# A change to a kernel

A Trainium2 kernel in Tile. Each change is traced through the code before it is run; then its result is given, and at the end why.

## The inputs

From the reference program:

~~~python
D_MODEL = 1024
BATCH = 1
SEQ = 1024
DEPTH = 1
DEC_BATCH = 8
DEC_SEQ = 8
PAST_LEN = 4096
PAGE_SIZE = 128
CONV_CH = D_MODEL
CONV_WIDTH = 31
N_SLOTS = 8
HEAD_DIM = 64
GROUPS = ((128, 1), (512, 4), (2048, 16))
N_GROUPS = len(GROUPS)
ATT_W = N_SLOTS * HEAD_DIM
QKV_W = N_GROUPS * ATT_W
Q_BLK = 128
ALPHA = (2.0 * DEPTH) ** 0.25
BETA = (8.0 * DEPTH) ** -0.25
LN_EPS = 1e-5
SPLITS = (CONV_CH, CONV_CH, CONV_CH, QKV_W, QKV_W, QKV_W, ATT_W, D_MODEL, D_MODEL)
IN_W = sum(SPLITS)
kernel_name = "gated_conformer_dilated_alibi_deepnorm_step"
_first_inputs = setup_inputs
_narrow_inputs = setup_inputs
~~~

The reference program's inputs, by name, type and shape:

~~~text
x_prompt: float32 [1, 1024, 1024]
x_sample: float32 [8, 8, 1024]
cache_kv_w128: float32 [8, 128, 2, 8, 64]
cache_kv_w512: float32 [8, 512, 2, 8, 64]
cache_kv_w2048: float32 [8, 2048, 2, 8, 64]
state_conv: float32 [8, 30, 1024]
w_in: float32 [1024, 10240]
b_in: float32 [10240]
conv_w: float32 [31, 1024]
conv_b: float32 [1024]
conv_ln_g: float32 [1024]
conv_ln_b: float32 [1024]
w_a: float32 [1024, 1024]
w_b: float32 [512, 1024]
w_out: float32 [1024, 1024]
ln_g: float32 [1024]
ln_b: float32 [1024]
~~~

## The kernel

This version passes the check below. Parts that the changes do not touch are left out, as marked.

~~~python
from contextlib import ExitStack
import numpy as np
import concourse.bass as bass
from concourse import mybir
from concourse._compat import with_exitstack
F32 = mybir.dt.float32
F32R = mybir.dt.float32r
AF = mybir.ActivationFunctionType
ALU = mybir.AluOpType
AX = mybir.AxisListType
PSUM = bass.MemoryType.PSUM
DRAM = bass.MemoryType.DRAM
P = 128
D = 1024
KT = D // P
NP_ = 1024
NS = 64
NT = NP_ + NS
CHUNKS = ((0, 384), (384, 352), (736, 352))
GROUPS = ((128, 1), (512, 4), (2048, 16))
ALPHA = 2.0 ** 0.25
EPS = 1e-5
NEG = -1e30
F_AVAL, F_AGATE, F_ZA, F_Q, F_K, F_V, F_ZB, F_GA, F_GB = 0, 8, 16, 24, 36, 48, 60, 64, 72
TCKW = {"schedule_with_timeline_sim": True}
HP = 1500
LP = -800
BURSTS = (((0, 1), (2, 3), (4, 5), (6, 7)), ((0, 1, 2, 3), (4, 5), (6, 7)), ((0, 1, 2, 3), (4, 5, 6, 7)))
SYNC = mybir.DependencyInfo(mybir.DependencyClass.Sync, mybir.DependencyReason.DATA)
V_SLOTS = (14, 15, 16, 17, 19, 21, 22, 23)
B_CONV = (2, 4, 6, 8, 11)
W_CONV = ((5,), (6,), (7,), ())
@with_exitstack
def trunk_kernel(ctx, tc, I, O):
    nc = tc.nc
    sync, act, dve, pool, pe = nc.sync, nc.scalar, nc.vector, nc.gpsimd, nc.tensor
    const = ctx.enter_context(tc.tile_pool(name="const", bufs=1))
    xs = ctx.enter_context(tc.tile_pool(name="xs", bufs=1))
    wp = ctx.enter_context(tc.tile_pool(name="wp", bufs=2))
    sp = ctx.enter_context(tc.tile_pool(name="sp", bufs=1))
    hp = ctx.enter_context(tc.tile_pool(name="hp", bufs=1))
    tiny = ctx.enter_context(tc.tile_pool(name="tiny", bufs=2))
    psm = ctx.enter_context(tc.tile_pool(name="psm", bufs=1, space=PSUM))
    dram = ctx.enter_context(tc.tile_pool(name="dram", bufs=1, space=DRAM))
    uid = [0]
    def nm(s):
        uid[0] += 1
        return f"{s}_{uid[0]}"
    def slot(i, shape, dt=F32, n="s"):
        return sp.tile(shape, dt, tag=f"S{i}", name=nm(n))
    def xslot(i, shape, dt=F32R, n="x"):
        return xs.tile(shape, dt, tag=f"X{i}", name=nm(n))
    def half(tag, shape, bufs, dt=F32):
        return hp.tile(shape, dt, tag=tag, bufs=bufs, name=nm(tag))
    def mm_ps():
        return psm.tile([P, 512], F32, tag="mm", bufs=3, name=nm("mm"))
    def s_ps():
        return psm.tile([P, 2, 512], F32, tag="S", bufs=1, name=nm("S"))
    def pt_ps():
        return psm.tile([P, 512], F32, tag="PT", bufs=2, name=nm("PT"))
    def o_ps():
        return psm.tile([P, 512], F32, tag="O", bufs=1, name=nm("O"))
    ones = const.tile([P, P], F32, name="ones")
    pool.memset(ones, 1.0 / D)
    warm = mm_ps()
    for i in range(9):
        pe.matmul(warm[:, :P], ones, ones, start=True, stop=True)
    raw_first = wp.tile([P, D], F32, tag="raw", name=nm("raw"))
    xraw = [[None] * KT for _ in CHUNKS]
    def x_load(ci, k0, kn, i):
        cn = CHUNKS[ci][1]
        t = slot(i, [P, kn, cn], n="xraw")
        sync.dma_start(out=t, in_=I[f"x{ci}"][:, k0:k0 + kn])
        for k in range(kn):
            xraw[ci][k0 + k] = t[:, k]
    for q in range(4):
        w = slice(q * 256, (q + 1) * 256)
        sync.dma_start(out=raw_first[:, w], in_=I["w_in"][F_Q][:, w])
        x_load(0, 2 * q, 2, 8 + q)
    raw_second = wp.tile([P, D], F32, tag="raw", name=nm("raw"))
    for q in range(2):
        w = slice(q * 512, (q + 1) * 512)
        sync.dma_start(out=raw_second[:, w], in_=I["w_in"][F_K][:, w])
    for ci, slots in ((1, (12, 13, 14)), (2, (15, 4, 5))):
        for j, i in enumerate(slots):
            x_load(ci, 3 * j, min(3, KT - 3 * j), i)
    xhi = [xslot(k, [P, NT]) for k in range(KT)]
    xlo = [xslot(8 + k, [P, NT]) for k in range(KT)]
    def split(dst_hi, dst_lo, src):
        h = act.activation(out=dst_hi, in_=src, func=AF.Copy)
        dve.tensor_tensor(out=dst_lo, in0=src, in1=dst_hi.bitcast(F32), op=ALU.subtract)
        return h
    def cload(name, shape):
        t = const.tile(shape, F32, name=nm(name))
        sync.dma_start(out=t, in_=I[name])
        return t
    def load_w(src, n, raw=None, parts=1):
        if raw is None:
            raw = wp.tile([P, D], F32, tag="raw", name=nm("raw"))
            sync.dma_start(out=raw[:, :n], in_=src)
        hi = wp.tile([P, D], F32R, tag="hi", name=nm("hi"))
        lo = wp.tile([P, D], F32R, tag="lo", name=nm("lo"))
        with tc.high_priority(HP):
            for i in range(0, n, n // parts):
                s = split(hi[:, i:i + n // parts], lo[:, i:i + n // parts], raw[:, i:i + n // parts])
            pace(s)
        return hi, lo
    copies = []
    for g, step in ((2, 255), (1, 252), (0, 120)):
        W = GROUPS[g][0]
        for b in range(8):
            for r in range(0, W - 8, step):
                copies.append((O[f"nb{g}"][b, r:r + step], I[f"cache{g}"][b, r + 8:r + 8 + step]))
    credit = [0.0, 0.0]
    def pace(ins):
        credit[0] += credit[1]
        while credit[0] >= 1.0 and copies:
            credit[0] -= 1.0
            dst, src = copies.pop(0)
            with tc.issue_after(ins.ins):
                act.dma_start(out=dst, in_=src)
    w0 = load_w(None, D, raw_first, parts=4)
    for ci, (c0, cn) in enumerate(CHUNKS):
        if ci == 1:
            w1 = load_w(None, D, raw_second, parts=2)
        for k in range(KT):
            split(xhi[k][:, c0:c0 + cn], xlo[k][:, c0:c0 + cn], xraw[ci][k])
    b_sb = cload("b_in", [P, 80])
    ident = cload("ident", [P, P])
# ... lines 130 to 135 left out
    eps = const.tile([P, 1], F32, name="eps")
    pool.memset(eps, EPS)
    bq8 = const.tile([P, 12], F32, name="bq8")
    dve.tensor_scalar(out=bq8, in0=b_sb[:, F_Q:F_Q + 12], scalar1=0.125, scalar2=None, op0=ALU.mult)
    done = [None]
    def proj_chunk(parts, c0, cn):
        ps = mm_ps()
        ops = []
        for hi, lo, xh, xl in parts:
            for k in range(len(xh)):
                w = slice(k * P, (k + 1) * P)
                x = slice(c0, c0 + cn)
                ops += [(hi[:, w], xh[k][:, x]), (hi[:, w], xl[k][:, x]), (lo[:, w], xh[k][:, x])]
        for i, (a, b) in enumerate(ops):
            done[0] = pe.matmul(ps[:, :cn], a, b, start=(i == 0), stop=(i == len(ops) - 1))
        return ps[:, :cn]
    def proj(parts, evac):
        for ci, (c0, cn) in enumerate(CHUNKS):
            evac(ci, c0, cn, proj_chunk(parts, c0, cn))
    def in_proj(f, evac, w=None):
        hi, lo = w or load_w(I["w_in"][f], D)
        proj([(hi, lo, xhi, xlo)], evac)
    def to_tile(dst, f, d, q=False):
        bias = bq8[:, f - F_Q:f - F_Q + 1] if q else b_sb[:, f:f + 1]
        def ev(ci, c0, cn, ps):
            n = min(cn, NP_ - c0)
            parts = [(dst[:, :NP_].rearrange("p (r i) -> p r i", r=d)[:, :, c0 // d:(c0 + n) // d],
                      ps[:, :n].rearrange("p (i r) -> p r i", r=d))]
            if d == 1:
                parts = [(dst[:, c0:c0 + cn], ps)]
            elif n < cn:
                parts.append((dst[:, NP_:], ps[:, n:]))
            for o, i in parts:
                act.activation(out=o, in_=i, func=AF.Identity, bias=bias, scale=0.125 if q else 1.0)
        return ev
    attn = [None] * 4
    keep = [slot(18, [P, NT], n="keep"), None, slot(20, [P, NT], n="keep")]
    qs = keep[0][:, :12 * NS].rearrange("p (g n) -> p g n", g=12)
    vn = [keep[2][:96, 512 * w:512 * w + 512] for w in range(2)]
    usv = []
    qkv_i = [0]
    rot = {}
    def rotate(key, slots):
        i = rot.get(key, 0)
        rot[key] = i + 1
        return slots[i % len(slots)]
    def qtiles(g):
        out = []
        for t in range(8):
            if g == 0:
                q = slice(t * P, (t + 1) * P)
                k = slice(max(t - 1, 0) * P, (t + 1) * P)
                out.append((q, k, 2 if t else 1, [t - 1, t] if t else [t]))
            elif g == 1:
                n, r = divmod(t, 4)
                q = slice(256 * r + P * n, 256 * r + P * (n + 1))
                k = slice(256 * r, 256 * r + P * (n + 1))
                out.append((q, k, 1 + n, [r, 4 + r] if n else [r]))
            else:
                q = slice(t * P, (t + 1) * P)
                out.append((q, q, 1, [t]))
        return out
    vd = dram.tile([3, NP_, 512], F32, name="vd")
    XP = None
    def project_v(g):
        nonlocal XP
        if XP is None:
            XP = slot(10, [P, KT, 2, NS], F32R, n="xp")
            for k in range(KT):
                pool.tensor_copy(out=XP[:, k, 0], in_=xhi[k][:, NP_:])
                pool.tensor_copy(out=XP[:, k, 1], in_=xlo[k][:, NP_:])
        wh, wl = [], []
        for i in range(4):
            raw = wp.tile([P, D], F32, tag="raw", name=nm("raw"))
            sync.dma_start(out=raw, in_=I["w_v"][g, :, i * D:(i + 1) * D])
            hi = slot(V_SLOTS[2 * i], [P, 2, 512], F32R, n="vhi")
            lo = slot(V_SLOTS[2 * i + 1], [P, 2, 512], F32R, n="vlo")
            with tc.high_priority(HP):
                s = split(hi.rearrange("p a b -> p (a b)"), lo.rearrange("p a b -> p (a b)"), raw)
                pace(s)
            wh += [hi[:, j] for j in range(2)]
            wl += [lo[:, j] for j in range(2)]
        vb = slot(11, [P, 512], n="vb")
        sync.dma_start(out=vb, in_=I["b_v"][g:g + 1].to_broadcast([P, 512]))
        n0 = NP_ - min(GROUPS[g][0], NP_)
        for t in range(9):
            ps = mm_ps()
            st = slot(rotate("vst", (12, 13)), [P, 512], n="vst")
            if t < 8:
                c = slice(t * P, (t + 1) * P)
                ops = []
                for k in range(KT):
                    ops += [(xhi[k][:, c], wh[k]), (xhi[k][:, c], wl[k]), (xlo[k][:, c], wh[k])]
                for i, (a, b) in enumerate(ops):
                    pe.matmul(ps, a, b, start=(i == 0), stop=(i == len(ops) - 1))
                dve.tensor_tensor(out=st, in0=ps, in1=vb, op=ALU.add)
                pool.dma_start(out=vd[g, c], in_=st)
                if t * P >= n0:
                    pool.dma_start(out=O[f"vt{g}"][t * P - n0:(t + 1) * P - n0], in_=st)
            else:
                ops = [(XP[:, k].rearrange("p a n -> p (a n)"), w[k]) for k in range(KT) for w in (wh, wl)]
                for i, (a, b) in enumerate(ops):
                    pe.matmul(ps, a, b, start=(i == 0), stop=(i == len(ops) - 1))
                act.activation(out=st[:NS], in_=ps[NS:], func=AF.Copy)
                dve.tensor_tensor(out=st[:NS], in0=ps[:NS], in1=st[:NS], op=ALU.add)
                dve.tensor_tensor(out=st[:NS], in0=st[:NS], in1=vb[:NS], op=ALU.add)
                for w in range(2):
                    pool.tensor_copy(out=vn[w][32 * g:32 * g + 32], in_=st[32 * w:32 * w + 32])
                pool.dma_start(out=O[f"vt{g}"][NP_ - n0:], in_=st[:NS])
    def load_v(f, g):
        vt = slot(rotate("vt", (6, 7)), [P, 8, P], n="vt")
        src = vd[g, :, f * P:(f + 1) * P]
        if g == 0:
            sync.dma_start(out=vt, in_=src.rearrange("(t p) x -> p t x", p=P))
        elif g == 1:
            for n in range(2):
                sync.dma_start(out=vt[:, 4 * n:4 * n + 4],
                               in_=src[512 * n:512 * n + 512].rearrange("(i r) x -> i r x", r=4))
        else:
            d = src.rearrange("(i t b) x -> b i t x", t=8, b=2)
            for b in range(2):
                sync.dma_start(out=vt[64 * b:64 * b + 64], in_=d[b])
        return vt
    pipe = []
    def visit(burst=None):
        with tc.high_priority(700):
            gate = pipe[-1]["exp"] if pipe else None
            if pipe and "pts" not in pipe[-1]:
                transposes(pipe[-1])
            if len(pipe) == 2 or burst is None:
                values(pipe.pop(0), gate)
            if burst:
                scores(burst, gate)
                pipe.append(burst)
    def together(m, gate):
        tc.add_manual_dep(m.ins, gate.ins.name, SYNC, reason="the row starts complete")
    def scores(x, gate):
        un = x["unit"]
        g, q, k, st, tiles = un["g"], un["q"], un["k"], un["st"], un["tiles"]
        off, n = {}, 0
        for t in x["tiles"]:
            off[t] = n
            n += tiles[t][2] * P
        ps = s_ps()
        for t in x["tiles"]:
            qc, kc, nb, _ = tiles[t]
            for h in range(2):
                hs = slice(64 * h, 64 * h + 64)
                m = pe.matmul(ps[:, h, off[t]:off[t] + nb * P], q[hs, qc], k[hs, kc], start=True, stop=True)
                if gate is not None:
                    together(m, gate)
                    gate = None
        pr = half("P", [P, 2, 512], 2)
        for t in x["tiles"]:
            nk = tiles[t][2] * P
            b0 = 0 if g == 2 else 256 - nk
            c = slice(off[t], off[t] + nk)
            for h in range(2):
                dve.tensor_tensor_reduce(out=pr[:, h, c], in0=ps[:, h, c], in1=un["bias"][:, h, b0:b0 + nk],
                                         scale=-1.0, scalar=3e38, op0=ALU.add, op1=ALU.min,
                                         accum_out=st[:, t, h, 0:1])
        blocks = []
        for t in x["tiles"]:
            c = slice(off[t], off[t] + tiles[t][2] * P)
            for h in range(2):
                x["exp"] = act.activation(out=pr[:, h, c], in_=pr[:, h, c], func=AF.Exp, scale=-1.0,
                                          bias=st[:, t, h, 0:1], accum_out=st[:, t, h, 1:2])
                blocks += [(t, h, j, off[t] + j * P) for j in range(tiles[t][2])]
        x["pr"], x["blocks"] = pr, blocks
    def transposes(x):
        blocks = x["blocks"]
        pts = half("PT", [P, 8, P], 2)
        for i0 in range(0, len(blocks), 4):
            part = blocks[i0:i0 + 4]
            pp = pt_ps()
            for i, (t, h, j, c) in enumerate(part):
                m = pe.transpose(pp[:, i * P:(i + 1) * P], x["pr"][:, h, c:c + P], ident)
                if i0 + i == 0:
                    together(m, x["exp"])
            src = pp[:, :len(part) * P]
            dst = pts[:, i0:i0 + len(part)].rearrange("p a b -> p (a b)")
            if i0:
                x["evac"] = act.activation(out=dst, in_=src, func=AF.Copy)
            else:
                dve.tensor_copy(out=dst, in_=src)
        x["pts"] = pts
    def values(x, gate):
        un = x["unit"]
        g, og, vt = un["g"], un["og"], un["vt"]
        place = {b[:3]: i for i, b in enumerate(x["blocks"])}
        first = True
        for t in x["tiles"]:
            _, _, nb, vb = un["tiles"][t]
            if t % 4 == 0:
                un["po"] = o_ps()
            po = un["po"]
            oc = slice((t % 4) * P, (t % 4 + 1) * P)
            for j in range(nb):
                for h in range(2):
                    m = pe.matmul(po[64 * h:64 * h + 64, oc], vt[:, vb[j], 64 * h:64 * h + 64],
                                  x["pts"][:, place[t, h, j]], start=(j == 0), stop=(j == nb - 1))
                    if first:
                        together(m, x["evac"])
                        if gate is not None and gate is not x["exp"]:
                            together(m, gate)
                        first = False
            if t % 4 == 3:
                t4 = t // 4
                if g == 0:
                    dst, src = og[:, 512 * t4:512 * (t4 + 1)], po
                elif g == 1:
                    dst = og[:, 512 * t4:512 * (t4 + 1)].rearrange("p (i r) -> p r i", r=4)
                    src = po.rearrange("p (r i) -> p r i", r=4)
                else:
                    dst = og.rearrange("p (i c) -> p c i", c=16)[:, 8 * t4:8 * t4 + 8]
                    src = po.rearrange("p (c i) -> p c i", c=8)
                if t4:
                    act.activation(out=dst, in_=src, func=AF.Copy)
                else:
                    dve.tensor_copy(out=dst, in_=src)
        if t == 7 and g:
            s2 = un["st"].rearrange("p t h x -> p t (h x)")
            scr = un["scr"]
            if g == 1:
                d = scr.rearrange("(n i r) x -> i n (r x)", n=2, r=4)
                pool.dma_start(out=d, in_=s2.rearrange("p (n r) x -> p n (r x)", n=2))
            else:
                d = scr.rearrange("(i t b) x -> b i t x", t=8, b=2)
                for b in range(2):
                    pool.dma_start(out=d[b], in_=s2[64 * b:64 * b + 64])
    def prompt_attention(f, g, q, k, vt, scr):
        bias = half("bias", [P, 2, 256], 1)
        sync.dma_start(out=bias, in_=I["pbias"][g, f])
        st = tiny.tile([P, 8, 2, 2], F32, tag="st", bufs=4, name=nm("st"))
        og = slot(rotate("O", (8, 9, 10, 11)), [P, NP_], n="og")
        un = {"g": g, "q": q, "k": k, "vt": vt, "scr": scr, "bias": bias, "st": st, "og": og, "tiles": qtiles(g)}
        for b in BURSTS[g]:
            visit({"unit": un, "tiles": b})
        return og, st if g == 0 else scr
    def combine(f, res):
        stn = tiny.tile([P, 3, 8, 4], F32, tag="stn", bufs=1, name=nm("stn"))
        dve.tensor_copy(out=stn[:, 0].rearrange("p t x -> p (t x)"), in_=res[0][1].rearrange("p t h x -> p (t h x)"))
        for g in (1, 2):
            pool.dma_start(out=stn[:, g], in_=res[g][1].rearrange("(t p) x -> p t x", p=P))
        nmax = stn.rearrange("p g t (h x) -> p g t h x", x=2)[:, :, :, :, 0]
        lsum = stn.rearrange("p g t (h x) -> p g t h x", x=2)[:, :, :, :, 1]
        mn = tiny.tile([P, 8, 2], F32, tag="mn", name=nm("mn"))
        e = tiny.tile([P, 3, 8, 2], F32, tag="e", bufs=1, name=nm("e"))
        el = tiny.tile([P, 3, 8, 2], F32, tag="el", bufs=1, name=nm("el"))
        den = tiny.tile([P, 8, 2], F32, tag="den", name=nm("den"))
        w = tiny.tile([P, 3, 2, 8], F32, tag="w", name=nm("w"))
        dve.tensor_tensor(out=mn, in0=nmax[:, 0], in1=nmax[:, 1], op=ALU.min)
        dve.tensor_tensor(out=mn, in0=mn, in1=nmax[:, 2], op=ALU.min)
        for g in range(3):
            dve.tensor_tensor(out=e[:, g], in0=mn, in1=nmax[:, g], op=ALU.subtract)
        ef = e.rearrange("p g t h -> p (g t h)")
        act.activation(out=ef, in_=ef, func=AF.Exp)
        for g in range(3):
            dve.tensor_tensor(out=el[:, g], in0=e[:, g], in1=lsum[:, g], op=ALU.mult)
        dve.tensor_tensor(out=den, in0=el[:, 0], in1=el[:, 1], op=ALU.add)
        dve.tensor_tensor(out=den, in0=den, in1=el[:, 2], op=ALU.add)
        dve.reciprocal(out=den, in_=den)
        for g in range(3):
            dve.tensor_tensor(out=w[:, g].rearrange("p h t -> p t h"), in0=e[:, g], in1=den, op=ALU.mult)
        pw = pt_ps()
        pe.transpose(pw[:48, :P], w.rearrange("p g h t -> p (g h t)"), ident)
        wt = half("PT", [48, P], 2)
        act.activation(out=wt, in_=pw[:48, :P], func=AF.Copy)
        wd = dram.tile([3, 2, NP_], F32, name=nm("wd"))
        pool.dma_start(out=wd.rearrange("g h (t p) -> (g h t) p", p=P), in_=wt)
        at = attn[f]
        for g in range(3):
            wb = slot(rotate("W", (12, 13)), [P, NP_], n="wb")
            for h in range(2):
                pool.dma_start(out=wb[64 * h:64 * h + 64, :], in_=wd[g, h:h + 1, :].to_broadcast([64, NP_]))
            if g == 0:
                dve.tensor_tensor(out=at[:, :NP_], in0=res[g][0], in1=wb, op=ALU.mult)
            else:
                dve.tensor_tensor(out=wb, in0=res[g][0], in1=wb, op=ALU.mult)
                dve.tensor_tensor(out=at[:, :NP_], in0=at[:, :NP_], in1=wb, op=ALU.add)
    PAD = 30
    cvd = dram.tile([8, P, NT], F32, name="cvd")
    def conv_channels(c):
        ub = slot(21 + c % 2, [P, PAD + NP_], n="ub")
        us = usv[c % 3]
        pool.memset(ub[:, :PAD], 0.0)
        sync.dma_start(out=us[:, :, :PAD], in_=I["state_conv"][c])
        wg = load_w(I["w_in"][F_AGATE + c], D)
        wv = load_w(I["w_in"][F_AVAL + c], D)
        b = b_sb[:, F_AVAL + c:F_AVAL + c + 1]
        bg = b_sb[:, F_AGATE + c:F_AGATE + c + 1]
        def spans(c0, cn):
            n = min(cn, NP_ - c0)
            out = [(slice(0, n), ub[:, PAD + c0:PAD + c0 + n], lambda a: a)]
            if n < cn:
                out.append((slice(n, cn), us[:, :, PAD:], lambda a: a.rearrange("p (b t) -> p b t", b=8)))
            return out
        for c0, cn in CHUNKS:
            ps = proj_chunk([(*wg, xhi, xlo)], c0, cn)
            for sl, dst, view in spans(c0, cn):
                act.activation(out=dst, in_=view(ps[:, sl]), func=AF.Sigmoid, bias=bg)
            yield
        for c0, cn in CHUNKS:
            ps = proj_chunk([(*wv, xhi, xlo)], c0, cn)
            for sl, dst, view in spans(c0, cn):
                dve.scalar_tensor_tensor(out=dst, in0=view(ps[:, sl]), scalar=b, in1=dst, op0=ALU.add, op1=ALU.mult)
            if c0 + cn < NT:
                yield
        pool.dma_start(out=O["convp"][c], in_=ub[:, NP_:])
        pool.dma_start(out=O["convs"][c], in_=us[:, :, 8:])
        with tc.high_priority(LP):
            conv(c, ub, us)
        yield
    def conv(c, ub, us):
        acc = slot(23, [P, NT], n="cv")
        accs = acc[:, NP_:].rearrange("p (b t) -> p b t", b=8)
        for j in range(31):
            w = convw[:, c, j:j + 1]
            if j == 0:
                cb = convb[:, c:c + 1]
                dve.tensor_scalar(out=acc[:, :NP_], in0=ub[:, :NP_], scalar1=w, scalar2=cb, op0=ALU.mult, op1=ALU.add)
                dve.tensor_scalar(out=accs, in0=us[:, :, :8], scalar1=w, scalar2=cb, op0=ALU.mult, op1=ALU.add)
            else:
                dve.scalar_tensor_tensor(out=acc[:, :NP_], in0=ub[:, j:j + NP_], scalar=w, in1=acc[:, :NP_],
                                         op0=ALU.mult, op1=ALU.add)
                dve.scalar_tensor_tensor(out=accs, in0=us[:, :, j:j + 8], scalar=w, in1=accs,
                                         op0=ALU.mult, op1=ALU.add)
        pool.dma_start(out=cvd[c], in_=acc)
    snew = dram.tile([3, 8, NS, NS], F32, name="snew")
    def sample_new_scores(f, g, q, k):
        t = half("sb", [NS, 2, NS], 2)
        ps = s_ps()
        for h in range(2):
            hs = slice(64 * h, 64 * h + 64)
            pe.matmul(ps[:NS, h, :NS], q[hs, NP_:], k[hs, NP_:], start=True, stop=True)
        act.activation(out=t, in_=ps[:NS, :, :NS], func=AF.Copy)
        pool.dma_start(out=snew[g, 2 * f:2 * f + 2].rearrange("h q k -> q h k"), in_=t)
    todo = []
    units = [(f, g) for f in range(4) for g in range(3)]
    qk = {}
    def project_qk(u):
        first = w01.pop() if w01 else None
        f, g = units[u]
        i3, d = g * 4 + f, GROUPS[g][1]
        new = [slot(rotate("qkv", (0, 1, 2, 3, 4, 5)), [P, NT], n="qkv") for _ in range(2)]
        evs = [to_tile(new[0], F_Q + i3, d, q=True), to_tile(new[1], F_K + i3, d)]
        if first:
            for c0, cn in CHUNKS:
                for (w, ev) in zip(first, evs):
                    ev(0, c0, cn, proj_chunk([(*w, xhi, xlo)], c0, cn))
        else:
            in_proj(F_Q + i3, evs[0])
            in_proj(F_K + i3, evs[1])
        pool.tensor_copy(out=qs[:, i3, :], in_=new[0][:, NP_:])
        t = new[1]
        dst, n = O[f"kt{g}"][f], min(GROUPS[g][0], NP_)
        if g == 1:
            pool.dma_start(out=dst[:, :n].rearrange("p (r i) -> p r i", r=4),
                           in_=t[:, :NP_].rearrange("p (r i) -> p r i", r=4)[:, :, P:])
            pool.dma_start(out=dst[:, n:], in_=t[:, NP_:])
        else:
            pool.dma_start(out=dst, in_=t[:, NP_ - n:])
        qk[u] = new
    w01 = [(w0, w1)]
    project_qk(0)
    project_qk(1)
    project_v(0)
    credit[1] = 1.7
    for u, (f, g) in enumerate(units):
        if g == 0:
            res = []
        q, k = qk.pop(u)
        sample_new_scores(f, g, q, k)
        scr = None if g == 0 else dram.tile([NP_, 4], F32, name=nm("scr"))
        res.append(prompt_attention(f, g, q, k, load_v(f, g), scr))
        if g == 0 and todo:
            combine(*todo.pop())
        if u + 2 < len(units):
            project_qk(u + 2)
        if u < 2:
            project_v(u + 1)
            if u == 1:
                keep[1] = slot(19, [P, NT], n="keep")
                usv += [keep[i][:, c:c + 304].rearrange("p (b t) -> p b t", b=8)
                        for i, c in ((0, 12 * NS), (1, 0), (1, 304))]
        if u in B_CONV:
            c = B_CONV.index(u)
            for _ in conv_channels(c):
                pass
        if g == 2:
            attn[f] = slot(14 + f, [P, NT], n="attn")
            todo.append((f, res))
    visit()
    visit()
    sbias = slot(6, [P, D], n="sbias")
    sync.dma_start(out=sbias, in_=I["sbias"])
    qf = slot(7, [P, 4, 2, P], n="qf01")
    qf2 = slot(8, [P, 512], n="qf2").rearrange("p (f n) -> p f n", f=4)
    pool.memset(qf, 0.0)
    pool.memset(qf2, 0.0)
    def qfull(g):
        return qf[:, :, g] if g < 2 else qf2
    kvs = [0, 1, 2, 5]
    odt = []
    tiles = []
    for pr in range(4):
        tiles += [[(I["g3k"][pr, f, r2], [P, 2, 512]) for r2 in range(2)] for f in range(4)]
        tiles += [[(I["g2k"][pr, f], [P, 4, 256]) for f in (0, 1)]]
        tiles += [[(I["g2k"][pr, f], [P, 4, 256]) for f in (2, 3)] + [(I["g1k"][pr], [P, 4, 256])]]
        tiles += [[(I["g3v"][pr, j, r2], [P, 2, 512]) for r2 in range(2)] for j in range(4)]
        tiles += [[(I["g2v"][pr, 0, r2], [P, 2, 512]) for r2 in range(2)]]
        tiles += [[(I["g2v"][pr, 1, r2], [P, 2, 512]) for r2 in range(2)] + [(I["g1v"][pr], [P, 2, 512])]]
    loaded = []
    def load_tiles():
        while tiles and sum(len(x) for x, _ in loaded) + len(tiles[0]) <= len(kvs):
            row = []
            for src, shape in tiles.pop(0):
                t = slot(kvs[0], shape, n="kv")
                kvs.append(kvs.pop(0))
                row.append(t)
                m = sync.dma_start(out=t, in_=src)
            loaded.append((row, m))
    def between():
        next(fill, None)
        return tc.issue_after(done[0].ins)
    def sample_visit(body):
        row, landed = loaded.pop(0)
        with between():
            first = body(row)
        tc.add_manual_dep(first.ins, landed.ins.name, SYNC, reason="the row starts complete")
        load_tiles()
    def quad(ps, w, t, start, stop, **kw):
        for r in range(4):
            rr = slice(32 * r, 32 * r + 32)
            m = pe.matmul(ps[rr], w(rr), t(r), start=start, stop=stop, tile_position=(0, rr.start), **kw)
            first = m if r == 0 else first
        return first
    def sample_queries(pr):
        w = pr // 2
        nb = half("bias", [P, 96], 1)
        sync.dma_start(out=nb, in_=I["nbias"][:, pr])
        sn = half("sb", [P, 3, 32], 2)
        for r in range(4):
            for g in range(3):
                sync.dma_start(out=sn[32 * r:32 * r + 32, g],
                               in_=snew[g, :, 16 * pr + r:16 * pr + 16:4, 32 * w:32 * w + 32].rearrange("h j k -> j h k"))
        sn = sn.rearrange("p g k -> p (g k)")
        for g in range(3):
            for h2 in range(2):
                hs = slice(64 * h2, 64 * h2 + 64)
                for f in range(4):
                    pool.tensor_copy(
                        out=qfull(g)[hs, f].rearrange("p (r j h) -> p r j h", r=4, j=4)[:, :, :, 2 * f + h2],
                        in_=qs[hs, g * 4 + f, 16 * pr:16 * pr + 16].rearrange("p (j r) -> p r j", r=4))
        return sn, nb
    def sample_scores(sn, nb):
        ps = s_ps()
        s3, s21 = ps[:, 0], ps[:, 1]
        for f in range(4):
            sample_visit(lambda kt: quad(s3, lambda rr: qfull(2)[:, f, rr], lambda r: kt[r // 2][:, r % 2], f == 0, f == 3))
        def middle(kt):
            ms = [quad(s21[:, :256], lambda rr: qfull(1)[:, f, rr], lambda r: kt[f % 2][:, r], f == 0, f == 3)
                  for f in fs]
            if len(kt) > 2:
                for f in range(4):
                    pe.matmul(s21[:, 256:], qfull(0)[:, f], kt[2][:, f], start=(f == 0), stop=(f == 3))
            return ms[0]
        for fs in ((0, 1), (2, 3)):
            sample_visit(middle)
        s32 = half("P", [P, 2, 512], 2)
        sx = [s32[:, 0], s32[:, 1], sn]
        mx = tiny.tile([P, 8], F32, tag="mx", name=nm("mx"))
        for i, (ps, n, bi) in enumerate(((s3, 512, sbias[:, :512]), (s21, 512, sbias[:, 512:]),
                                         (sn, 96, nb))):
            dve.tensor_tensor_reduce(out=sx[i], in0=ps[:, :n], in1=bi, scale=-1.0, scalar=3e38,
                                     op0=ALU.add, op1=ALU.min, accum_out=mx[:, i:i + 1])
        dve.tensor_reduce(out=mx[:, 3:4], in_=mx[:, 0:3], axis=AX.X, op=ALU.min)
        for i in range(3):
            act.activation(out=sx[i], in_=sx[i], func=AF.Exp, scale=-1.0, bias=mx[:, 3:4],
                           accum_out=mx[:, 4 + i:5 + i])
        dve.tensor_reduce(out=mx[:, 7:8], in_=mx[:, 4:7], axis=AX.X, op=ALU.add)
        dve.reciprocal(out=mx[:, 7:8], in_=mx[:, 7:8])
        return sx, mx
    def sample_values(pr, sx, mx):
        for _ in range(2):
            next(fill, None)
        ptw = half("PT", [P, 2, 4, P], 2)
        pts = [ptw[:, 0], ptw[:, 1]]
        ptn = half("sb", [96, P], 2)
        with between():
            for i in range(2):
                pp = pt_ps()
                for j in range(4):
                    pe.transpose(pp[:, j * P:(j + 1) * P], sx[i][:, j * P:(j + 1) * P], ident)
                dve.tensor_copy(out=pts[i].rearrange("p a b -> p (a b)"), in_=pp)
            pp = pt_ps()
            pe.transpose(pp[:96, :P], sx[2], ident)
            act.activation(out=ptn, in_=pp[:96, :P], func=AF.Copy)
        po = o_ps()
        for j in range(4):
            sample_visit(lambda vt: quad(po, lambda rr: pts[0][:, j, rr], lambda r: vt[r // 2][:, r % 2], j == 0, False,
                                         skip_group_check=True))
        def middle(vt):
            first = quad(po, lambda rr: pts[1][:, b2, rr], lambda r: vt[r // 2][:, r % 2], False, False,
                         skip_group_check=True)
            if b2:
                for i in range(2):
                    pe.matmul(po, pts[1][:, 2 + i], vt[2][:, i], start=False, stop=False, skip_group_check=True)
                pe.matmul(po, ptn, vn[pr // 2], start=False, stop=True, skip_group_check=True)
            return first
# ... lines 646 to 665 left out
    sga = dram.tile([8, P, NT], F32, name="sga")
    sgb = dram.tile([8, P, NT], F32, name="sgb")
    def gated(f, func, i):
        st = slot(i, [P, NT], n="gst")
        def ev(ci, c0, cn, ps):
            act.activation(out=st[:, c0:c0 + cn], in_=ps, func=func, bias=b_sb[:, f:f + 1])
        in_proj(f, ev)
        return st
    def gate_b(f, dst):
        st = slot(rotate("gst", (3, 4)), [P, NT], n="gst")
        hi, lo = load_w(I["w_in"][f], D)
        for c0, cn in CHUNKS:
            act.activation(out=st[:, c0:c0 + cn], in_=proj_chunk([(hi, lo, xhi, xlo)], c0, cn), func=AF.Sigmoid,
                           bias=b_sb[:, f:f + 1])
            if c0 + cn == NT:
                pool.dma_start(out=dst, in_=st)
            yield
    def filling():
        gates = [(F_GB + i, sgb[i]) for i in range(8)] + [(F_GA + i, sga[i]) for i in range(8)]
        for cs in W_CONV:
            for c in cs:
                yield from conv_channels(c)
            for _ in range(4):
                yield from gate_b(*gates.pop(0))
    fill = filling()
    credit[1] = 0.0
# ... lines 692 to 702 left out
    for _ in fill:
        pass
    sample_out()
    credit[1] = 1.25
# ... lines 707 to 711 left out
    def chan_mean(parts):
        tot = slot(0, [P, NT], n="tot")
        dve.tensor_tensor(out=tot, in0=parts[0], in1=parts[1], op=ALU.add)
        for x in parts[2:]:
            dve.tensor_tensor(out=tot, in0=tot, in1=x, op=ALU.add)
        return tot
    tot = chan_mean(cv)
    mean = slot(1, [P, NT], n="mean")
    for c0, cn in CHUNKS:
        ps = o_ps()
# ... lines 722 to 735 left out
    for c0, cn in CHUNKS:
        ps = o_ps()
# ... lines 738 to 742 left out
    def newton(y, v, t):
        dve.tensor_tensor(out=t, in0=y, in1=y, op=ALU.mult)
        dve.tensor_tensor(out=t, in0=t, in1=v, op=ALU.mult)
        dve.tensor_scalar(out=t, in0=t, scalar1=-0.5, scalar2=1.5, op0=ALU.mult, op1=ALU.add)
        dve.tensor_tensor(out=y, in0=y, in1=t, op=ALU.mult)
# ... lines 748 to 753 left out
    for f in range(4):
        hh = slot(hb_slots[2 * f], [P, NT], F32R, n="hbh")
        hl = slot(hb_slots[2 * f + 1], [P, NT], F32R, n="hbl")
        def ev(ci, c0, cn, ps, f=f, hh=hh, hl=hl):
            s = slice(c0, c0 + cn)
            z = half("sb", [P, 384], 2)
            act.activation(out=z[:, :cn], in_=ps, func=AF.Silu, bias=b_sb[:, F_ZB + f:F_ZB + f + 1])
            dve.tensor_tensor(out=z[:, :cn], in0=z[:, :cn], in1=attn[f][:, s], op=ALU.mult)
            split(hh[:, s], hl[:, s], z[:, :cn])
# ... lines 763 to 767 left out
    def ld(tag, src, c0, cn):
        t = half(tag, [P, 384], 2)
        sync.dma_start(out=t[:, :cn], in_=src[:, c0:c0 + cn])
        return t[:, :cn]
    tf = []
    for i in range(8):
        hi, lo = load_w(I["w_b"][i], 512)
        t = slot((0, 1, 2, 3, 16, 17, 4, 5)[i], [P, NT], n="tf")
        sg = [ld(rotate("sg", ("P", "PT")), sgb[i], c0, cn) for c0, cn in CHUNKS]
        def ev(ci, c0, cn, ps, t=t, sg=sg):
            dve.tensor_tensor(out=t[:, c0:c0 + cn], in0=ps, in1=sg[ci], op=ALU.mult)
        proj([(hi, lo, hbh, hbl)], ev)
# ... lines 780 to 786 left out
    for i in range(8):
        hi, lo = load_w(I["w_a"][i], D)
        sg = [ld(rotate("sg", ("P", "PT")), sga[i], c0, cn) for c0, cn in CHUNKS]
        def ev(ci, c0, cn, ps, t=tf[i], sg=sg):
            dve.tensor_tensor(out=sg[ci], in0=ps, in1=sg[ci], op=ALU.mult)
            dve.tensor_tensor(out=t[:, c0:c0 + cn], in0=t[:, c0:c0 + cn], in1=sg[ci], op=ALU.add)
# ... lines 793 to 795 left out
    for k in range(8):
        raw = wp.tile([P, D], F32, tag="raw", name=nm("raw"))
# ... lines 798 to 810 left out
    for i, t in enumerate((0, 1, 2, 3, 8, 4, 5, 6, 7)):
        n = min(P, NT - t * P)
        half_tile, last = n < P, i == 8
        mh = wp.tile([P, 8, P], F32R, tag="hi", name=nm("mh"))
# ... lines 815 to 817 left out
        else:
            ml = wp.tile([P, 8, P], F32R, tag="lo", name=nm("ml"))
            for k in range(8):
                split(mh[:, k], ml[:, k], tf[k][:, t * P:t * P + n])
        xr = wp.tile([P, D], F32, tag="raw", name=nm("xr"))
        sync.dma_start(out=xr[:n], in_=I["x"][t * P:t * P + n])
        r = xslot(8 + i % 2, [P, D], F32, n="r")
        bs = tiny.tile([P, 4, 6], F32, tag="bs", name=nm("bs"))
        for c0, cn in ((0, 512), (512, 256), (768, 256)) if last else ((0, 512), (512, 512)):
# ... lines 827 to 844 left out
        mv = tiny.tile([P, 8], F32, tag="mv", name=nm("mv"))
# ... lines 846 to 876 left out
    row = np.arange(P)
# ... lines 878 to 880 left out
    sb = np.full((P, 1024), NEG, np.float64)
# ... lines 882 to 907 left out
    for i, (c0, cn) in enumerate(CHUNKS):
        z[f"x{i}"] = c(x[c0:c0 + cn].T.reshape(KT, P, cn).transpose(1, 0, 2))
    def wtile(w):
        k, n = w.shape
        return c(w.reshape(k // P, P, n // P, P).transpose(2, 1, 0, 3).reshape(n // P, P, k))
    z["w_in"] = wtile(a["w_in"])
# ... lines 914 to 939 left out
_OUTS = {"y": (NT, D), "convp": (8, P, 30), "convs": (8, P, 8, 30)}
# ... lines 941 to 946 left out
    res = [o["y"][:NP_].reshape(1, NP_, D), o["y"][NP_:].reshape(8, 8, D)]
    kv = []
    for g, (w, _) in enumerate(GROUPS):
# ... lines 950 to 958 left out
    for g, (w, _) in enumerate(GROUPS):
# ... lines 960 to 964 left out
def kernel(**inputs):
# ... lines 966 to 970 left out
    ins = {k: nc.dram_tensor(f"in_{k}_dram", v.shape, mybir.dt.from_np(v.dtype), kind="ExternalInput").ap()
           for k, v in arrays.items()}
    outs = {k: nc.dram_tensor(f"out_{k}_dram", s, F32, kind="ExternalOutput").ap() for k, s in _OUTS.items()}
# ... lines 974 to 979 left out
~~~

## The check

Each version is built for the chip and then run in the instruction-level simulator with its race detector on. The run must end, and the outputs must be finite and agree with the reference within bounds. A version can fail by a data race, a semaphore race, a deadlock, NaN or inf, wrong values, a read of memory that it has not written, or a refusal by the build. The simulator fills memory that was never written with NaN and refuses most reads of bytes that still belong to an earlier tile. Tile gives a tile its slot at its first write; tiles of one tag take their slots in the order in which the code first writes them, while other ready work may be reordered; a deadlock over slots is found when the kernel is built.

## Change 1, to the kernel above

~~~diff
--- before.py
+++ after.py
@@ -28,7 +28,8 @@
 BURSTS = (((0, 1), (2, 3), (4, 5), (6, 7)), ((0, 1, 2, 3), (4, 5), (6, 7)), ((0, 1, 2, 3), (4, 5, 6, 7)))
 SYNC = mybir.DependencyInfo(mybir.DependencyClass.Sync, mybir.DependencyReason.DATA)
 V_SLOTS = (14, 15, 16, 17, 19, 21, 22, 23)
-B_CONV = (2, 4, 6, 8, 11)
+PAIRS = ((5,), (6, 7), (8, 9), (10, 11), ())
+VISITS = (3, 6, 12, 16, 20, 24, 29, 34, 39)
 W_CONV = ((5,), (6,), (7,), ())
 @with_exitstack
 def trunk_kernel(ctx, tc, I, O):
@@ -197,6 +198,7 @@
         return out
     vd = dram.tile([3, NP_, 512], F32, name="vd")
     XP = None
+    ready = set()
     def project_v(g):
         nonlocal XP
         if XP is None:
@@ -227,21 +229,24 @@
                 for k in range(KT):
                     ops += [(xhi[k][:, c], wh[k]), (xhi[k][:, c], wl[k]), (xlo[k][:, c], wh[k])]
                 for i, (a, b) in enumerate(ops):
-                    pe.matmul(ps, a, b, start=(i == 0), stop=(i == len(ops) - 1))
+                    done[0] = pe.matmul(ps, a, b, start=(i == 0), stop=(i == len(ops) - 1))
                 dve.tensor_tensor(out=st, in0=ps, in1=vb, op=ALU.add)
                 pool.dma_start(out=vd[g, c], in_=st)
                 if t * P >= n0:
                     pool.dma_start(out=O[f"vt{g}"][t * P - n0:(t + 1) * P - n0], in_=st)
+                yield
             else:
                 ops = [(XP[:, k].rearrange("p a n -> p (a n)"), w[k]) for k in range(KT) for w in (wh, wl)]
                 for i, (a, b) in enumerate(ops):
-                    pe.matmul(ps, a, b, start=(i == 0), stop=(i == len(ops) - 1))
+                    done[0] = pe.matmul(ps, a, b, start=(i == 0), stop=(i == len(ops) - 1))
                 act.activation(out=st[:NS], in_=ps[NS:], func=AF.Copy)
                 dve.tensor_tensor(out=st[:NS], in0=ps[:NS], in1=st[:NS], op=ALU.add)
                 dve.tensor_tensor(out=st[:NS], in0=st[:NS], in1=vb[:NS], op=ALU.add)
                 for w in range(2):
                     pool.tensor_copy(out=vn[w][32 * g:32 * g + 32], in_=st[32 * w:32 * w + 32])
                 pool.dma_start(out=O[f"vt{g}"][NP_ - n0:], in_=st[:NS])
+                ready.add(("v", g))
+                yield
     def load_v(f, g):
         vt = slot(rotate("vt", (6, 7)), [P, 8, P], n="vt")
         src = vd[g, :, f * P:(f + 1) * P]
@@ -363,15 +368,13 @@
                 d = scr.rearrange("(i t b) x -> b i t x", t=8, b=2)
                 for b in range(2):
                     pool.dma_start(out=d[b], in_=s2[64 * b:64 * b + 64])
-    def prompt_attention(f, g, q, k, vt, scr):
+    def prompt_unit(f, g, q, k, scr):
         bias = half("bias", [P, 2, 256], 1)
         sync.dma_start(out=bias, in_=I["pbias"][g, f])
         st = tiny.tile([P, 8, 2, 2], F32, tag="st", bufs=4, name=nm("st"))
         og = slot(rotate("O", (8, 9, 10, 11)), [P, NP_], n="og")
-        un = {"g": g, "q": q, "k": k, "vt": vt, "scr": scr, "bias": bias, "st": st, "og": og, "tiles": qtiles(g)}
-        for b in BURSTS[g]:
-            visit({"unit": un, "tiles": b})
-        return og, st if g == 0 else scr
+        un = {"g": g, "q": q, "k": k, "scr": scr, "bias": bias, "st": st, "og": og, "tiles": qtiles(g)}
+        return un, (og, st if g == 0 else scr)
     def combine(f, res):
         stn = tiny.tile([P, 3, 8, 4], F32, tag="stn", bufs=1, name=nm("stn"))
         dve.tensor_copy(out=stn[:, 0].rearrange("p t x -> p (t x)"), in_=res[0][1].rearrange("p t h x -> p (t h x)"))
@@ -464,11 +467,11 @@
     snew = dram.tile([3, 8, NS, NS], F32, name="snew")
     def sample_new_scores(f, g, q, k):
         t = half("sb", [NS, 2, NS], 2)
-        ps = s_ps()
+        ps = mm_ps()[:NS, :2 * NS].rearrange("p (h n) -> p h n", h=2)
         for h in range(2):
             hs = slice(64 * h, 64 * h + 64)
-            pe.matmul(ps[:NS, h, :NS], q[hs, NP_:], k[hs, NP_:], start=True, stop=True)
-        act.activation(out=t, in_=ps[:NS, :, :NS], func=AF.Copy)
+            pe.matmul(ps[:, h], q[hs, NP_:], k[hs, NP_:], start=True, stop=True)
+        act.activation(out=t, in_=ps, func=AF.Copy)
         pool.dma_start(out=snew[g, 2 * f:2 * f + 2].rearrange("h q k -> q h k"), in_=t)
     todo = []
     units = [(f, g) for f in range(4) for g in range(3)]
@@ -483,9 +486,14 @@
             for c0, cn in CHUNKS:
                 for (w, ev) in zip(first, evs):
                     ev(0, c0, cn, proj_chunk([(*w, xhi, xlo)], c0, cn))
+                    yield
         else:
-            in_proj(F_Q + i3, evs[0])
-            in_proj(F_K + i3, evs[1])
+            for x, ev in zip((F_Q, F_K), evs):
+                w = load_w(I["w_in"][x + i3], D)
+                for ci, (c0, cn) in enumerate(CHUNKS):
+                    ev(ci, c0, cn, proj_chunk([(*w, xhi, xlo)], c0, cn))
+                    if x == F_Q or ci < 2:
+                        yield
         pool.tensor_copy(out=qs[:, i3, :], in_=new[0][:, NP_:])
         t = new[1]
         dst, n = O[f"kt{g}"][f], min(GROUPS[g][0], NP_)
@@ -496,37 +504,60 @@
         else:
             pool.dma_start(out=dst, in_=t[:, NP_ - n:])
         qk[u] = new
+        yield
     w01 = [(w0, w1)]
-    project_qk(0)
-    project_qk(1)
-    project_v(0)
-    credit[1] = 1.7
+    def beside():
+        for g in range(3):
+            yield from project_v(g)
+            if g == 0:
+                credit[1] = 1.7
+            yield from project_qk(2 + g)
+        keep[1] = slot(19, [P, NT], n="keep")
+        usv.extend(keep[i][:, c:c + 304].rearrange("p (b t) -> p b t", b=8) for i, c in ((0, 12 * NS), (1, 0), (1, 304)))
+        for c in range(5):
+            for x in PAIRS[c]:
+                yield from project_qk(x)
+            yield from conv_channels(c)
+    for u in range(2):
+        for _ in project_qk(u):
+            pass
+    fill = beside()
+    steps = 0
+    n = 0
     for u, (f, g) in enumerate(units):
         if g == 0:
             res = []
-        q, k = qk.pop(u)
-        sample_new_scores(f, g, q, k)
-        scr = None if g == 0 else dram.tile([NP_, 4], F32, name=nm("scr"))
-        res.append(prompt_attention(f, g, q, k, load_v(f, g), scr))
-        if g == 0 and todo:
-            combine(*todo.pop())
-        if u + 2 < len(units):
-            project_qk(u + 2)
-        if u < 2:
-            project_v(u + 1)
-            if u == 1:
-                keep[1] = slot(19, [P, NT], n="keep")
-                usv += [keep[i][:, c:c + 304].rearrange("p (b t) -> p b t", b=8)
-                        for i, c in ((0, 12 * NS), (1, 0), (1, 304))]
-        if u in B_CONV:
-            c = B_CONV.index(u)
-            for _ in conv_channels(c):
-                pass
+        for bi, burst in enumerate(BURSTS[g]):
+            n += 1
+            while steps < (VISITS[n - 1] if n <= len(VISITS) else VISITS[-1] + 2.75 * (n - len(VISITS))) or (u not in qk):
+                next(fill, None)
+                steps += 1
+            if bi == 0:
+                q, k = qk[u]
+                scr = None if g == 0 else dram.tile([NP_, 4], F32, name=nm("scr"))
+                un, r = prompt_unit(f, g, q, k, scr)
+                res.append(r)
+            elif bi == 1:
+                while ("v", g) not in ready:
+                    next(fill, None)
+                    steps += 1
+                un["vt"] = load_v(f, g)
+            with tc.issue_after(done[0].ins):
+                visit({"unit": un, "tiles": burst})
+                if bi == 0:
+                    sample_new_scores(f, g, q, k)
+            if todo and g == 0 and bi == 1:
+                combine(*todo.pop())
         if g == 2:
             attn[f] = slot(14 + f, [P, NT], n="attn")
             todo.append((f, res))
-    visit()
-    visit()
+    for _ in range(2):
+        for _ in range(2):
+            next(fill, None)
+        with tc.issue_after(done[0].ins):
+            visit()
+    for _ in fill:
+        pass
     sbias = slot(6, [P, D], n="sbias")
     sync.dma_start(out=sbias, in_=I["sbias"])
     qf = slot(7, [P, 4, 2, P], n="qf01")
~~~

### Trace

1. The hunks, in order.
- `B_CONV` gives way to `PAIRS` and `VISITS`, the pacing tables.
- `project_v` becomes a generator, records `done[0]` and adds to `ready`. It touches "mm", S10 to S13 and `V_SLOTS`.
- `prompt_attention` becomes `prompt_unit`: no `vt`, no visits. It touches "bias" (1 buffer), "st" (4) and S8 to S11.
- `sample_new_scores` moves from "S", shape [P, 2, 512], to one "mm" tile viewed [64, 2, 64].
- `project_qk` becomes a generator over S0 to S5.
- The main loop pulls steps from `beside()` between visits, moves `load_v` to `bi == 1`, moves `combine` to `bi == 1`, and wraps visits in `issue_after`.

2. The steps of `fill`. `project_v` yields 9 times. `project_qk` yields 3 + 2 + 1 = 6 times. `conv_channels` yields 3 + 2 + 1 = 6 times. The order is v0 1–9, qk2 10–15, v1 16–24, qk3 25–30, v2 31–39, qk4 40–45, qk5 46–51, conv0 52–57, qk6 58–63, qk7 64–69, conv1 70–75, qk8 76–81, qk9 82–87, conv2 88–93, qk10 94–99, qk11 100–105, conv3 106–111, conv4 112–117.

3. The visits. There are 4 + 3 + 2 = 9 bursts per f, 36 in all. Steps reached: n=1: 3. n=2: 6, raised to 9 by the `ready` loop. n=3: 12, n=4: 16, n=5: 20, n=6: 24 (v1 ready), n=7: 29, n=8: 34, n=9: 39 (v2 ready). After that the target is 39 + 2.75(n−9): n=10: 42, n=14: 53, n=17: 61 raised to 63 for qk6 only at n=19 (67 by then), n=36: 114. Unit 5 starts at n=17 and needs 51; unit 7 at n=23 has 78 against 69; unit 9 at n=28 has 92 against 87; unit 11 at n=35 has 111 against 105. The tail pulls four more, covering 115 to 117. Both inner `while` loops end.

4. Is `vt` set before it is read? `values` of burst n is traced in visit n+2, when `len(pipe) == 2`. `un["vt"]` is set at `bi == 1`, before visit n+1. For g = 2 with two bursts this still holds. All nine `vd[g]` tiles are traced before `ready.add`, so `load_v` follows its writers. S6 and S7 alternate, and unit u+2 loads long after the last `values` of unit u.

5. The q/k slots. Unit u takes pair u mod 3. Its last readers are `scores` of its last burst. Unit 0 ends at n=4 (step 16); qk3 first writes at 25. Unit 1 ends at n=7 (29); qk4 starts at 40. Unit 2 ends at n=9 (39); qk5 starts at 46. Unit 3 ends at n=13 (50); qk6 at 58. Unit 4 ends at n=16 (59); qk7 at 64. Unit 5 ends at n=18 (64); qk8 at 76. Unit 6 ends at n=22 (75); qk9 at 82. Unit 7 ends at n=25 (83); qk10 at 94. Unit 8 ends at n=27 (89); qk11 at 100. Every overwrite is traced after the last read, so no slot cycle forms here.

6. The `og` slots against `XP` and `vb`. Rotation gives unit 0 S8, unit 1 S9, unit 2 S10, unit 3 S11. `XP` holds S10 until step 39. The `og` of unit 2 is first written in `values` of burst 8, traced in visit 10, after step 42. `vb` of v2 in S11 is last read at step 39, and the `og` of unit 3 is first written at t = 3, burst 11, visit 13. Unit 4 reuses S8, written in visit 16, and `combine(0)` read S8 after visit 11. Each taker follows the previous tile's readers.

7. Does `combine` read complete data? At u = 3, `bi == 1`, n = 11: visit 11 pops burst 9, the last of unit 2, which writes the second half of `og` and sends `st` to `scr`. `combine` is traced after that visit. `attn[0]` in S14 and `wb` in S12 and S13 are written after v2 ended at step 39. `keep[1]` takes S19 at step 46, and the conv tiles take S21 to S23 from step 52. The "st" tag has 4 buffers, and unit 4 is the first to need a freed one, at n = 14, traced after `combine(0)`, the last read of unit 0's. Nothing is read early.

8. The `issue_after` edges point to `done[0]`, a matmul traced earlier, on the same engine. They follow trace order and add no backward edge. `done[0]` is set by `project_qk(0)` before first use. The "mm" tile of `sample_new_scores` is allocated between steps, when each earlier `ps` already has its evacuation traced ahead of the `yield`, so the ring of 3 drains.

9. The new PSUM layout of `sample_new_scores`. The tile is `psm.tile([P, 512], F32, tag="mm")`, 2 KiB per partition, one bank. For h = 0: `hs` = 0:64, output partitions 0–63, columns 0–63. For h = 1: `hs` = 64:128, output partitions 0–63, columns 64–127 of the same bank. Each is its own group with `start=True, stop=True`. The second start clears the bank's written-bits but not the data, and nothing accumulates afterwards, so that hazard closes. The copy reads exactly the 64 × 128 written elements.

10. Do the two matmuls run on different row tiles? The Trainium skill, page "TensorE: Matmul & The Clock Gate", states that the row of the tile position comes from the partition where the operands start in SBUF, and that matmuls in distinct row groups run concurrently. `q[hs, NP_:]` and `k[hs, NP_:]` start at partition 0 and then at 64, with 64 rows each. These are two row tiles, issued one after the other in the same loop.

11. Is that legal in one bank? The Trainium skill, page "PSUM — Partial Sum Buffer", states that different row tiles cannot access one bank at the same time, that software must synchronize them, and that two such writes of one tiling mode into one bank and quadrant raise the collision error at four or more fp32 columns. Here both write quadrants 0 and 1 of one bank with 64 columns. Tile gives two TensorE instructions queue order only, which does not separate row tiles. The old line `ps[:NS, h, :NS]` on a [P, 2, 512] tile placed h = 1 at byte 2048, the second bank, as `scores` still does. `issue_after` orders both behind `done[0]`, not one behind the completion of the other, and no `together` edge joins them. The pair is unguarded, first at n = 1 and again in all twelve units.

12. Space: no new tag or larger tile appears, and PSUM stays at 3 + 2 + 2 + 1 = 8 banks. Parts of `sample_values` and `sample_out` are left out; the finding does not rest on them.

13. Weighing. Slot orders, reads of `vt`, `vd` and `og`, and the pacing loops close on the printed lines, so the build should complete without a slot deadlock. The one open fault is the pair of row-tile matmuls in step 11, present on every schedule and met in unit 0. The forecast is a PSUM bank conflict reported as a data race.

Verdict before the run: it fails with a data race (chance of passing: 12 in 100).

### Result

The version failed with a data race.

~~~text
PsumBankConflict: PSUM bank conflict (core 0): PE WRITE(mm_92_704) and the earlier PE WRITE(mm_92_704) both use PSUM bank 1, partitions 0-31, and nothing orders them: the earlier instruction is PE instruction #374 and engine PE is only synchronized with PE instructions through #321. PSUM collision: two Tensor Engine matmuls from different row tiles (stationary operands at SBUF partitions 0 and 64, tiling mode 64x64) write the same PSUM bank quadrant (partitions 0-63 and 0-63) without ordering. The PE array runs different row tiles of one tiling mode concurrently; on trn2 this is NRT error 1004 (PSUM_COLLISION) at 4 or more fp32 columns per matmul and silently wrong sums at 1-2 columns.
Prior Instruction I-705 :  PE Matmult wait:S[DVE_49]>=40 out=[dt.float32@mm_92_704_set:[[512, 64], [1, 64]]] in=[dt.float32@qkv_45_224_set+1024:[[1088, 64], [1, 64]], dt.float32@qkv_44_223_set+1024:[[1088, 64], [1, 64]]] start_tensor_calc=True stop_tensor_calc=True tile_size=(64, 64) tile_position=(0, 0) 
Current Instruction I-706 :  PE Matmult out=[dt.float32@mm_92_704_set+64:[[512, 64], [1, 64]]] in=[dt.float32@qkv_45_224_set+70656:[[1088, 64], [1, 64]], dt.float32@qkv_44_223_set+70656:[[1088, 64], [1, 64]]] start_tensor_calc=True stop_tensor_calc=True tile_size=(64, 64) tile_position=(64, 0)  update:S[PE_49]+=2
~~~

## Trying a fix

Step 11 of the trace found this fault: `mm_92_704` is the single "mm" tile of `sample_new_scores`, and I-705 and I-706 are its `h` = 0 and `h` = 1 matmuls, row tiles 0 and 64. Here each head gets its own bank, so each takes its own "mm" tile.

~~~diff
--- before.py
+++ after.py
@@ -468,9 +468,9 @@
     def sample_new_scores(f, g, q, k):
         t = half("sb", [NS, 2, NS], 2)
-        ps = mm_ps()[:NS, :2 * NS].rearrange("p (h n) -> p h n", h=2)
+        ps = [mm_ps()[:NS, :NS] for _ in range(2)]
         for h in range(2):
             hs = slice(64 * h, 64 * h + 64)
-            pe.matmul(ps[:, h], q[hs, NP_:], k[hs, NP_:], start=True, stop=True)
-        act.activation(out=t, in_=ps, func=AF.Copy)
+            pe.matmul(ps[h], q[hs, NP_:], k[hs, NP_:], start=True, stop=True)
+            act.activation(out=t[:, h], in_=ps[h], func=AF.Copy)
         pool.dma_start(out=snew[g, 2 * f:2 * f + 2].rearrange("h q k -> q h k"), in_=t)
     todo = []
~~~

Two live tiles never share a bank, so the row tiles at 0 and 64 write separate banks, and "S" stays out of the pair. PSUM stays at eight banks. The pair holds two of the three "mm" buffers, but each copy frees its own and earlier projections have their evacuations traced, so a slot cycle is not expected. The remaining risk is a later fault in the new interleaving or in left-out lines. Chance of passing: 85 in 100.

The patched version passed the check.

The run confirms the cause, and it builds with two "mm" tiles live for the pair, so no slot cycle formed; the patched version was not run on a chip. The patch cures the fault: each head writes its own bank, and no ordering edge is added between the two matmuls. It gives up the single "mm" tile and the single copy per unit.

## Why change 1 failed

The Trainium skill, page "PSUM — Partial Sum Buffer", gives the deciding rule: different row tiles cannot access one bank at the same time, and software must keep them apart. Disjoint columns do not help. Before the change the [P, 2, 512] tile gave each head its own bank. The repair restores that with separate tiles, so it meets the whole-bank rule quoted on that page as well as the check by quadrant. On a chip: not run.

The trace in hindsight. The forecast was right. Step 11 decided it, on the layout of step 9 and the row tiles of step 10.

Step 3 is false in "61 raised to 63 for qk6": no raise occurs, because n=19 already has 67 steps (39 + 2.75 × 10 = 66.5) against the 63 needed. Step 7 is false in "`keep[1]` takes S19 at step 46": the slot comes at the first write, the `state_conv` load of `conv_channels(1)`, at step 70. Step 4 is false in "All nine `vd[g]` tiles": only `t < 8` writes `vd[g, c]`, so there are eight, and they are still traced before `ready.add`. None of these touches the finding.

The build found no slot deadlock, as steps 5 to 8 expected. The patched version passed, so no second fault that the check finds was hidden behind the first.

To carry over. When a change packs the outputs of several matmuls into one PSUM tile, compare the start partitions of their SBUF operands. Unordered matmuls from different row tiles of one tiling mode must not write the same PSUM bank quadrant, even at disjoint columns; the check reports such a pair.
